# A change to a kernel

A Trainium2 kernel in raw Bass. Each change is traced through the code before it is run; then its result is given, and at the end why.

## The inputs

From the reference program:

~~~python
D_MODEL = 1024
BATCH = 1
SEQ = 256
DEPTH = 2
N_MEM = 256
EPS = 1e-6
DA_HEADS = 8
DA_HEAD_DIM = 64
DA_V_DIM = 2 * DA_HEAD_DIM
DA_WIDTH = DA_HEADS * DA_V_DIM
DA_QK_COLS = DA_HEADS * 2 * DA_HEAD_DIM
DA_LAMBDA_STD = 0.1
Q_BLOCK = 128
SSM_EXPAND = 2
SSM_INNER = SSM_EXPAND * D_MODEL
SSM_HEAD_DIM = 64
SSM_HEADS = SSM_INNER // SSM_HEAD_DIM
SSM_GROUPS = 4
SSM_STATE = 128
SSM_CONV = 5
SSM_CHUNK = 128
SSM_BC_COLS = SSM_GROUPS * SSM_STATE
SSM_CONV_CH = SSM_INNER + 2 * SSM_BC_COLS
SSM_DT_COLS = 2 * SSM_HEADS
DT_MIN = 0.001
DT_MAX = 0.1
XA_HEADS = 4
XA_HEAD_DIM = D_MODEL // XA_HEADS
XA_WIDTH = XA_HEADS * XA_HEAD_DIM
N_BRANCH = 3
GATE_COLS = N_BRANCH * D_MODEL
IN_SIZES = (DA_QK_COLS, DA_QK_COLS, DA_WIDTH, SSM_INNER, SSM_CONV_CH, SSM_DT_COLS, XA_WIDTH, GATE_COLS)
IN_COLS = sum(IN_SIZES)
BRANCH_IN = DA_WIDTH + SSM_INNER + XA_WIDTH
FFN_HIDDEN = -(-8 * D_MODEL // (3 * 256)) * 256
kernel_name = "hybrid_diffattn_bimamba2_memxattn_encoder"
~~~

The reference program's inputs, by name, type and shape:

~~~text
x: float32 [1, 256, 1024]
mem: float32 [1, 256, 1024]
mix_norm_g: float32 [2, 1024]
w_in: float32 [2, 1024, 12352]
da_lambda_q1: float32 [2, 64]
da_lambda_k1: float32 [2, 64]
da_lambda_q2: float32 [2, 64]
da_lambda_k2: float32 [2, 64]
da_subln_g: float32 [2, 128]
ssm_conv_w: float32 [2, 5, 3072]
ssm_conv_b: float32 [2, 3072]
ssm_dt_bias: float32 [2, 2, 32]
ssm_A_log: float32 [2, 2, 32]
ssm_D: float32 [2, 32]
ssm_norm_g: float32 [2, 2048]
mem_norm_g: float32 [2, 1024]
w_mem_kv: float32 [2, 1024, 2048]
w_branch: float32 [2, 4096, 1024]
w_out: float32 [2, 1024, 1024]
ffn_norm_g: float32 [2, 1024]
w_ffn_in: float32 [2, 1024, 5632]
w_ffn_out: float32 [2, 2816, 1024]
final_norm_g: float32 [1024]
~~~

## The kernel

This version passes the check below. Parts that the changes do not touch are left out, as marked.

~~~python
import math
from contextlib import ExitStack
import concourse.bass as bass
from concourse import mybir
F32 = mybir.dt.float32
F32R = mybir.dt.float32r
BF16 = mybir.dt.bfloat16
U32 = mybir.dt.uint32
ACT = mybir.ActivationFunctionType
ALU = mybir.AluOpType
AX = mybir.AxisListType
P = 128
D = 1024
T = 256
NT = T // P
KT = D // P
# ... lines 17 to 25 left out
FFN = 2816
FT = FFN // P
# ... lines 28 to 34 left out
RING = 4
LOOKAHEAD = 3
UT = 2
UC = 512
# ... lines 39 to 42 left out
def layer_groups():
# ... lines 44 to 46 left out
    g += [("k", 1, 4, "T"), ("v", 1, 4, "N"), ("xbc", 2, 4, "T"), ("z", 3, 4, "N"), ("z", 0, 4, "N")]
    g += [("z", 1, 4, "N"), ("gate0", 0, 4, "N"), ("z", 2, 4, "N"), ("br0", 0, 4, "N"), ("xbc", 3, 4, "T")]
    g += [("gate0", 1, 4, "N"), ("br0", 1, 4, "N"), ("gate2", 0, 4, "N"), ("br2", 0, 4, "N"), ("gate2", 1, 4, "N")]
# ... lines 50 to 56 stand in the diff
FIRST_UNIT = [sum(x[2] for x in GROUPS[:i]) for i in range(len(GROUPS))]
UNITS = sum(x[2] for x in GROUPS)
NGROUPS = len(GROUPS)
UNIT_GROUP = [i for i, x in enumerate(GROUPS) for _ in range(x[2])]
assert UNITS % RING == 0 and NGROUPS % 2 == 0
GI = {(x[0], x[1]): i for i, x in enumerate(GROUPS)}
N_FFN = FT // 2
CONV_ORDER = (4, 5, 0, 1, 2, 3)
DA_BANK = (3, 3, 3, 3)
XS_BANK = (0, 1, 0, 1, 0, 0, 0, 0)
SSM_BANK = (0, 1, 0, 1, 0, 1, 2, 3)
def layer_plan():
    plan = {engine: {} for engine in ("sp", "pe", "act", "dve", "pool")}
    def put(u, engine, kind, i=0):
        plan[engine].setdefault(u, []).append((kind, i))
    def first(kind, b):
        return FIRST_UNIT[GI[kind, b]]
    late = {("q", 0): 1, ("z", 0): 2, ("k", 1): 1, ("z", 2): 1, ("v", 0): 2, ("xbc", 1): 1, ("z", 3): 2}
    for g, (kind, b, units, _) in enumerate(GROUPS):
        if kind == "mk":
            put(FIRST_UNIT[g] + units + 1, "dve", "mk", g)
        if kind in ("mv", "xq", "q", "k", "v", "xbc", "z", "gate0", "gate1", "gate2"):
# ... lines 79 to 188 left out
    u = first("ffn", 0)
    put(u, "pe", "ffn_turn", 1)
    put(u, "act", "ffn_high", 1)
    put(u, "dve", "ffn_low", 1)
    put(u + 1, "dve", "ffn_sum")
# ... lines 194 to 199 stand in the diff
    put(u + 7, "dve", "mem_rstd")
    for b in range(4):
        put(u + 9 + 2 * b, "pe", "mem_turn", b)
        put(u + 10 + 2 * b, "act", "mem_high", b)
        put(u + 10 + 2 * b, "dve", "mem_low", b)
    put(first("down", 1) + 9, "dve", "fin_bias")
    return plan
PLAN = layer_plan()
def pool_splits(u):
# ... lines 209 to 215 stand in the diff
          side_uses):
    ctx = ExitStack()
    with ctx:
        def sb(name, cols, dtype=F32):
            return ctx.enter_context(nc.sbuf_tensor(name, [P, cols], dtype))
# ... lines 221 to 227 stand in the diff
        with nc.sbuf_tensor("actLf", [P, 32 * T], F32) as actLf:
            pass
        actL_t = sb("actL", 32 * T, F32R)
        raw_t = sb("w_raw", RING * UT * UC)
        wH_t, wL_t = sb("wH", RING * UT * UC, F32R), sb("wL", RING * UT * UC, F32R)
        regA, regB, scr = sb("regA", 6144), sb("regB", 6144), sb("scr", 6400)
        dts = sb("dts", 5 * P)
        aH_t, aL_t = sb("aH", P, F32R), sb("aL", P, F32R)
# ... lines 236 to 238 left out
        ident = sb("ident", P)
        upR, loR, onesR = (sb(n, P, F32R) for n in ("upR", "loR", "onesR"))
        cs_rows = nc.dram_tensor("cs_rows", (NT, 2 * SH, P), F32, kind="Internal").ap()
        small = sb("small", 96)
        gmem = sb("gmem", 8 * DEPTH)
        junk = sb("junk", UC, BF16)
        slopes = sb("slopes", 2 * P, BF16)
# ... lines 246 to 252 stand in the diff
        wL = wL_t[:, :].rearrange("p (s k c) -> p s k c", s=RING, k=UT)
        DA_A, SSM_A, XA_A, MEM_A, MRG_A = 0, 8, 24, 24, 0
        mkT, mvN, xqT = v3(actHf[:, T * (SSM_A + 8):T * (SSM_A + 16)], KT), v3(regA[:, 2048:4096], NT), v3(regA[:, 4096:6144], KT)
# ... lines 256 to 264 left out
        rdiag, rstd = v3(regB[:, 2048:2304], NT), regB[:, 2304:2560]
# ... lines 266 to 277 left out
        cb = [scr[:, 2560:3072], scr[:, 3072:3584]]
        cbprod = v3(regA[:, 4096:5120], SG)
        csT = scr[:, 4624:4752]
        ytmp = scr[:, 0:512]
        xsd = [scr[:, 512:1024], scr[:, 1024:1536]]
        xw = [regA[:, 5632:6144], scr[:, 1536:2048]]
# ... lines 284 to 289 stand in the diff
        dt_e, dt_u, dt_x, dt_l, dt_c = (scr[:, P * i:P * (i + 1)] for i in range(5))
        dtT = scr[0:64, 640:896]
        ones = onesR[:, :].bitcast(F32)
# ... lines 293 to 302 left out
        rs = [small[:, 40 + 4 * i:44 + 4 * i] for i in range(2)]
        nl = [small[:, 48 + 2 * i:50 + 2 * i] for i in range(2)]
        ss, sr = small[:, 56:64], small[:, 64:72]
# ... lines 306 to 312 stand in the diff
        raw_in = [sem(f"raw_in{s}") for s in range(RING)]
        h_done = [sem(f"h_done{s}") for s in range(RING)]
        l_done = [sem(f"l_done{s}") for s in range(RING)]
        unit_used = [sem(f"unit_used{s}") for s in range(RING)]
        psum_free = [sem(f"psum_free{i}") for i in range(2)]
        side_free = [sem(f"side_free{i}") for i in range(4)]
        tri_ready, ident_ready, ones_ready = sem("tri_ready"), sem("ident_ready"), sem("ones_ready")
        par_turned, lam_sum, lam_exp = (sem(n) for n in ("par_turned", "lam_sum", "lam_exp"))
        mem_diag, mem_bcast, mem_turned, mem_h, mem_ready, mem_std = (sem(n) for n in (
            "mem_diag", "mem_bcast", "mem_turned", "mem_h", "mem_ready", "mem_std"))
        x_half = sem("x_half")
        sq_done, sum_done, std_done, hn_done, h_turned, hh_done, h_ready = (sem("norm_" + n) for n in (
            "sq", "sum", "std", "scaled", "turned", "h", "ready"))
        f_turned, f_high, f_ready, f_sq, f_sum, f_std, f_diag, f_row = (sem("ffn_" + n) for n in (
            "turned", "h", "ready", "sq", "sum", "std", "diag", "row"))
        sp_pace, pe_pace = sem("sp_pace"), sem("pe_pace")
        xa_sc, xa_max, xa_exp, xa_p, xa_turned, xa_copied, xa_pv, xa_h, xa_y = (sem("xa_" + n) for n in (
            "sc", "max", "exp", "p", "turned", "copied", "pv", "h", "y"))
        da_sc, da_max, da_exp, da_att, da_turned, da_copied, da_pv, da_sd, da_n, da_yt, da_h, da_y = (
            sem("da_" + n) for n in ("sc", "max", "exp", "att", "turned", "copied", "pv", "sd", "n",
                                     "yt", "h", "y"))
        conv_done, silu_done, xs_turned, xs_ready = (sem(n) for n in (
            "conv_done", "silu_done", "xs_turned", "xs_ready"))
        dt_copied, dt_turned, dt_abs, dt_exp, dt_u1, dt_ln, a_ready, cs_done, cs_sub, cs_exp, dt_ready = (sem(n) for n in (
            "dt_copied", "dt_turned", "dt_abs", "dt_exp", "dt_u1", "dt_ln", "a_ready", "cs_done", "cs_sub", "cs_exp", "dt_ready"))
        cb_done, cb_ready, diff_done, exp_done, m_done, diag_done = (sem("ssm_" + n) for n in (
            "cb", "cb_ready", "diff", "exp", "m", "diag"))
        rowf_in = [sem(f"rowf_in{b}") for b in range(len(RF))]
        rowb_in = [sem(f"rowb_in{b}") for b in range(len(RB))]
        cst_turned, cst_copied, cst_stored, log_done = (sem(n) for n in (
            "cst_turned", "cst_copied", "cst_stored", "dt_log"))
        base_ready, fwd_done = sem("dt_base"), sem("ssm_fwd")
        slope_ready = sem("slope_ready")
        prod_done, cbdiag_done, dgain_done = sem("cb_prod"), sem("cb_diag"), sem("d_gain")
        xw_done, off_done, xsd_done, y_done, sd_done, n_done, yt_done, gh_done, ssm_y = (
# ... lines 348 to 355 stand in the diff
        w_in_v = w_in.rearrange("l (k p) c -> l p k c", p=P)
        w_kv_v = w_mem_kv.rearrange("l (k p) c -> l p k c", p=P)
        w_br_v = w_branch.rearrange("l (k p) c -> l p k c", p=P)
# ... lines 359 to 361 left out
        def cols(view, lay, k, col, n=UC):
            return view[lay, :, k:k + UT, col:col + n]
        def unit_source(lay, g, c):
# ... lines 365 to 372 left out
            if kind in ("out", "outb"):
                return cols(w_out_v, lay, k + (4 if kind == "outb" else 0), UC * b)
            if kind.startswith("br"):
                first = {"br0": 0, "br1": 8, "br2": 24}[kind]
                return cols(w_br_v, lay, first + k, UC * b)
            col = {"xq": XQ0, "q": DA_Q, "k": DA_K, "v": DA_V, "xbc": XBC0, "z": Z0, "gate0": GATE0,
                   "gate1": GATE0 + D, "gate2": GATE0 + 2 * D}[kind]
# ... lines 380 to 385 stand in the diff
            return lay * (NGROUPS // 2) + g // 2 + 2
        def wait_full(eng, lay, g):
            u = FIRST_UNIT[g] + GROUPS[g][2] - 1
            eng.wait_ge(unit_used[u % RING], use(lay, u) + 2)
        def wait_evacuated(eng, lay, kind, b):
            g = GI[kind, b]
            eng.wait_ge(psum_free[g % 2], used_after(lay, g))
        def each_step(engine, unit_fn, evac_fn, step_fn):
            u = 0
            while u < UNITS:
                g = UNIT_GROUP[u]
                c = u - FIRST_UNIT[g]
                unit_fn(u, g, c)
                if c == GROUPS[g][2] - 1:
                    evac_fn(g)
                for step in PLAN[engine].get(u, []):
                    step_fn(*step)
                u += 1
# ... lines 404 to 409 left out
        def _(sp):
# ... lines 411 to 414 left out
            def load(lay, u):
# ... lines 416 to 422 left out
                sp.wait_ge(l_done[slot], n + 1)
                sp.sem_inc(sp_pace, 1)
                if kind == "ffn":
                    dst = raw[:, slot].rearrange("p k (s c) -> p k s c", s=2)
# ... lines 427 to 429 left out
                elif kind == "dt":
                    dst = raw[:, slot].rearrange("p k c -> p (k c)")[:, 0:256].rearrange("p (k c) -> p k c", k=4)
                    sp.dma_start(dst, w_in_v[lay, :, 4 * c:4 * c + 4, DT0:DT0 + 64]).then_inc(raw_in[slot], 32)
                else:
                    src = unit_source(lay + u // UNITS, g, c)
                    sp.dma_start(raw[:, slot], src).then_inc(raw_in[slot], 32)
# ... lines 436 to 446 left out
            for lay in range(DEPTH):
                def step(lay, kind, i):
                    if kind == "mem_load" and lay < DEPTH - 1:
                        sp.wait_ge(y_done, 8 * lay + 8)
                        sp.sem_inc(sp_pace, 1)
                        for part in range(2):
                            load_mem(part)
                    elif kind == "rows":
                        g, c, hf = tick(i)
                        if i == 0:
                            sp.wait_ge(cst_stored, 16 * lay + 16)
                            sp.wait_ge(xa_pv, XH * lay + XH)
                        elif i >= len(RF):
                            sp.wait_ge(diff_done, 16 * lay + i - len(RF) + 1)
                        if i == 1:
                            sp.sem_inc(sp_pace, 1)
                            sp.wait_ge(cbdiag_done, lay + 1)
                        elif i >= len(RB):
                            sp.wait_ge(diag_done, 16 * lay + i - len(RB) + 1)
                        sp.sem_inc(sp_pace, 1)
                        q = slice(HPG * g + 4 * hf, HPG * g + 4 * hf + 4)
                        sp.dma_start(RF[i % len(RF)], cs_rows[c, q, :].partition_broadcast(P)
                                     ).then_inc(rowf_in[i % len(RF)], 16)
                        q = slice(SH + HPG * g + 4 * hf, SH + HPG * g + 4 * hf + 4)
                        sp.dma_start(RB[i % len(RB)], cs_rows[c, q, :].partition_broadcast(P)
                                     ).then_inc(rowb_in[i % len(RB)], 16)
                each_step("sp", lambda u, g, c: load(lay, u + LOOKAHEAD), lambda g: None, lambda *s: step(lay, *s))
            sp.wait_ge(hid_ready, N_FFN * DEPTH)
# ... lines 475 to 479 left out
        def _(pe):
            side = [0, 0, 0, 0]
            def take(lay, bank):
                pe.wait_ge(side_free[bank], lay * side_uses[bank] + side[bank] + 1)
                side[bank] += 1
            def mm(o, l, r, first, last):
                return nc.tensor.matmul(o, l, r, start=first, stop=last, skip_group_check=True)
# ... lines 487 to 517 left out
            def wait_operand(lay, kind, b, c):
# ... lines 519 to 532 left out
                elif kind == "outb" and b == 0:
                    pe.wait_ge(mrg_ready, 4 * lay + c + 3)
                elif kind == "down" and b == 0:
                    pe.wait_ge(hid_ready, N_FFN * lay + c + 1)
# ... lines 537 to 542 stand in the diff
                wait_operand(lay, kind, b, c)
                pe.wait_ge(h_done[slot], use(lay, u) + 1)
                aH_, aL_, a0 = operand(kind)
                first_unit, last_unit = c == 0 and kind != "outb", c == units - 1 and kind != "out"
                if layout == "T":
                    for m in range(4):
                        for kk in range(UT):
                            k = a0 + UT * c + kk
                            w_h = wH[:, slot, kk, P * m:P * (m + 1)]
                            o = dst[:, T * m:T * (m + 1)]
                            new = first_unit and kk == 0
                            mm(o, w_h, aH_[:, k, :], new and m % 2 == 0, False)
                            mm(o, w_h, aL_[:, k, :], False, False)
                    pe.wait_ge(l_done[slot], use(lay, u) + 2)
                    for m in range(4):
# ... lines 558 to 563 stand in the diff
                    for t in range(NT):
                        for kk in range(UT):
                            k = a0 + UT * c + kk
                            a_h, a_l = aH_[:, k, P * t:P * (t + 1)], aL_[:, k, P * t:P * (t + 1)]
                            o = dst[:, UC * t:UC * (t + 1)]
                            mm(o, a_h, wH[:, slot, kk, :], False, False)
                            mm(o, a_l, wH[:, slot, kk, :], False, False)
# ... lines 571 to 573 left out
                elif layout == "N":
# ... lines 575 to 582 left out
                    pe.wait_ge(l_done[slot], use(lay, u) + 2)
# ... lines 584 to 588 left out
                else:
# ... lines 590 to 592 left out
                    pe.wait_ge(l_done[slot], use(lay, u) + 2)
# ... lines 594 to 600 left out
            def step(lay, kind, i):
# ... lines 602 to 613 left out
                elif kind == "mrg_turn":
                    pe.wait_ge(mrg_sum, 2 * lay + i + 1)
                    for b in range(2 * i, 2 * i + 2):
                        take(lay, b)
                        turn(S[b], lambda t, k: mrg[:, t, P * (2 * b + k):P * (2 * b + k + 1)]).then_inc(mrg_turned, 1)
                elif kind == "ffn_turn":
                    pe.wait_ge(x_half, 4 * lay + 3 + i)
                    for b in range(2 * i, 2 * i + 2):
# ... lines 622 to 631 stand in the diff
                        mem_turn(lay, i)
                elif kind == "mem_row":
                    take(lay, 0)
                    pe.wait_ge(mem_diag, lay + 1)
                    for t in range(NT):
                        ins = mm(S[0][:, P * t:P * (t + 1)], ones, mdiag[:, t, :], True, True)
# ... lines 638 to 698 left out
                elif kind == "da_out":
                    bank = DA_BANK[i]
# ... lines 701 to 707 left out
                elif kind == "xs_turn":
                    bank = XS_BANK[i]
# ... lines 710 to 716 left out
                elif kind == "dt_turn":
                    take(lay, 1)
                    pe.wait_ge(dt_copied, lay + 1)
                    pe.sem_inc(pe_pace, 1)
# ... lines 721 to 724 left out
                elif kind == "dt_sums":
# ... lines 726 to 734 left out
                    mm(S[0][:, P:2 * P], onesR[:, :], aL_t[:, :], False, True).then_inc(cs_done, 1)
# ... lines 736 to 754 left out
                elif kind == "off":
# ... lines 756 to 759 left out
                    mm(S[3][:, :], cb[i // 2 % 2][:, P * (2 - c):P * (3 - c)], xw[i % 2], True, True).then_inc(off_done, 1)
                elif kind == "diag":
                    g, c, hf = tick(i)
                    bank = 1 + i // 2 % 2
# ... lines 764 to 772 left out
                elif kind == "ssm_turn":
                    g, c = i // 2, i % 2
                    bank = SSM_BANK[i]
# ... lines 776 to 787 left out
        def _(act):
# ... lines 789 to 791 left out
            for v in (conv_b, mix_norm_g, ffn_norm_g, ssm_norm_g):
                src = v.rearrange("l (c q) -> (l c) q", q=P)
                act.dma_start(prm[at:at + src.shape[0], 2, :], src).then_inc(par_in, 16)
                at += src.shape[0]
            act.dma_start(prm[112:114, 2, :], subln_g).then_inc(par_in, 16)
            for s in range(RING):
                act.sem_inc(unit_used[s], 1)
            act.sem_inc(x_half, 2)
# ... lines 800 to 813 left out
            def evac(lay, g):
                kind, b = GROUPS[g][:2]
                pair = g % 2
                src = PS[pair]
                if kind in ("xq", "q", "k"):
                    wait_full(act, lay, g)
                    dst = xqT[:, 4 * b:4 * b + 4, :] if kind == "xq" else (qT if kind == "q" else kT)[b]
                    nc.scalar.copy(dst, v3(src[:, :], 4)).then_inc(psum_free[pair], 1)
                elif kind == "v":
                    wait_full(act, lay, g)
                    nc.scalar.copy(vN[b], v3(src[:, :], NT)).then_inc(psum_free[pair], 1)
                elif kind == "mv":
                    act.wait_ge(mem_diag, lay + 1)
                    wait_full(act, lay, g)
                    for t in range(NT):
                        ins = nc.scalar.activation(mvN[:, t, UC * b:UC * (b + 1)], src[:, UC * t:UC * (t + 1)], ACT.Copy,
                                                   scale=mr[:, t:t + 1])
                    ins.then_inc(psum_free[pair], 1)
                elif kind == "xbc":
                    wait_full(act, lay, g)
                    n = CONV_ORDER.index(b)
                    if n > 0:
                        act.wait_ge(conv_done, 6 * lay + n)
                    nc.scalar.copy(cin[:, :, 2:2 + T], v3(src[:, :], 4))
                    for j in range(4):
                        t = 4 * b + j
                        q = CONV_T * 2 + t
                        ins = nc.scalar.activation(conv_tile(n)[:, j, :], src[:, T * j:T * (j + 1)], ACT.Identity,
                                                   bias=p_cb[:, t:t + 1], scale=p_cw[:, q:q + 1])
                    ins.then_inc(psum_free[pair], 1)
                elif kind == "z":
                    act.wait_ge(da_pv, HEADS * lay + HALF) if b < 2 else act.wait_ge(da_sc, HEADS * lay + HEADS)
                    wait_full(act, lay, g)
                    nc.scalar.activation(zN[:, :, UC * b:UC * (b + 1)], v3(src[:, :], NT),
                                         ACT.Silu).then_inc(psum_free[pair], 1)
                elif kind.startswith("gate"):
                    wait_full(act, lay, g)
                    before = sum(x[0].startswith("br") for x in GROUPS[:g])
                    if before and kind + str(b) != "gate11":
# ... lines 853 to 864 stand in the diff
                nc.scalar.activation(mtmp[:, D * t:D * (t + 1)], memN[:, t, :], ACT.Square,
                                     accum_out=ms[:, t:t + 1])
# ... lines 867 to 888 left out
            def step(lay, kind, i):
                if kind == "evac":
                    evac(lay, i)
                elif kind == "norm_square":
                    act.wait_ge(x_in, 16)
                    for h in range(2):
                        act.wait_ge(x_half, 4 * lay + 1 + h)
# ... lines 896 to 911 left out
                        high_turned(b, p_ffn).then_inc(f_high, 1)
                    square_half(i).then_inc(f_sq, 1)
# ... lines 914 to 919 stand in the diff
                            mem_square(lay, t)
                        mem_root()
# ... lines 922 to 924 left out
                elif kind == "xa_exp":
# ... lines 926 to 934 left out
                    ins.then_inc(side_free[b], 1)
                    act.drain().then_inc(xa_exp, 1)
                elif kind == "xa_copy":
                    act.wait_ge(xa_turned, XH * lay + i + 1)
                    nc.scalar.copy(attT, v3(S[2][:, :], 2)).then_inc(side_free[2], 1)
                    act.drain().then_inc(xa_copied, 1)
                elif kind == "xa_high":
                    act.wait_ge(xa_pv, XH * lay + i + 1)
                    nc.scalar.copy(actH[:, XA_A + 2 * i:XA_A + 2 * i + 2, :], v3(S[3][:, :], 2)).then_inc(xa_h, 1)
                elif kind == "da_exp":
# ... lines 945 to 950 left out
                    for q in range(4):
# ... lines 952 to 955 left out
                        if q % 2 == 1:
                            ins.then_inc(side_free[q // 2], 1)
# ... lines 958 to 960 left out
                elif kind == "da_copy":
                    act.wait_ge(da_turned, HEADS * lay + i + 1)
                    nc.scalar.copy(attT, v3(S[2][:, :], 2)).then_inc(side_free[2], 1)
                    act.drain().then_inc(da_copied, 1)
                elif kind == "da_head":
# ... lines 966 to 970 left out
                    ins.then_inc(side_free[2], 1)
# ... lines 972 to 987 left out
                elif kind == "xs_copy":
                    b, t = i // 2, i % 2
                    act.wait_ge(xs_turned, 8 * lay + i + 1)
                    bank = XS_BANK[i]
                    nc.scalar.copy(xsN[b][:, t, :], S[bank][:, :]).then_inc(side_free[bank], 1)
                    act.drain().then_inc(xs_ready, 1)
                elif kind == "dt_copy":
                    g = GI["dt", 0]
                    wait_full(act, lay, g)
                    nc.scalar.copy(dtT, PS[g % 2][0:64, 0:T]).then_inc(psum_free[g % 2], 1)
# ... lines 998 to 1009 left out
                elif kind == "cs_store":
                    act.wait_ge(cst_turned, lay + 1)
                    nc.scalar.copy(csT, S[1][:, 0:P]).then_inc(side_free[1], 1)
# ... lines 1013 to 1015 left out
                elif kind == "cb_rows":
# ... lines 1017 to 1020 left out
                    nc.scalar.copy(cb[i % 2], S[0][:, :]).then_inc(side_free[0], 1)
# ... lines 1022 to 1060 left out
            act.dma_start(xN, x.rearrange("b (t p) d -> p (b t) d", p=P)).then_inc(x_in, 16)
            act.wait_ge(row_in, 16 * ROW_LOADS)
            nc.scalar.activation(rows3[:, :, 64:128], rows3[:, :, 64:128], ACT.Exp)
            act.wait_ge(lam_sum, 1)
            nc.scalar.activation(lam4, lam4, ACT.Exp)
            act.drain().then_inc(lam_exp, 1)
# ... lines 1067 to 1077 stand in the diff
            act.wait_ge(fin_bias, 1)
            for t in range(NT):
                act.wait_ge(fin_x, t + 1)
                nc.scalar.activation(squares[2 + t], xN[:, t, UC:2 * UC], ACT.Square, accum_out=xss[:, 2 + t:3 + t])
# ... lines 1082 to 1085 left out
            nc.scalar.activation(fin[:, 1, 0:UC], fin[:, 1, 0:UC], ACT.Copy, scale=xr[:, 1:2]).then_inc(fin_first, 1)
# ... lines 1087 to 1090 left out
        def _(pool):
# ... lines 1092 to 1108 left out
            def split_l(lay, u):
# ... lines 1110 to 1115 left out
                nc.gpsimd.tensor_tensor(wL[:, slot].rearrange("p k c -> p (k c)")[:, q],
                                        raw[:, slot].rearrange("p k c -> p (k c)")[:, q],
                                        wH[:, slot].rearrange("p k c -> p (k c)")[:, q].bitcast(F32),
                                        ALU.subtract).then_inc(l_done[slot], 1)
            def step(lay, kind, i):
                g, c = i // 2, i % 2
                if kind == "weigh":
                    pool.wait_ge(xs_ready, 8 * lay + 2 * g + 2)
                    if i == 0:
                        pool.wait_ge(dt_ready, lay + 1)
                    elif i == 1:
                        pool.wait_ge(da_turned, HEADS * lay + HEADS)
                    else:
                        pool.wait_ge(off_done, 8 * lay + i - 1)
                    q = 64 * (1 - c) + SH * (1 - c) + HPG * g
                    nc.gpsimd.tensor_tensor(v3(xw[i % 2], HPG), v3(xsN[g][:, 1 - c, :], HPG),
                                            wgt[:, q:q + HPG].unsqueeze(2).broadcast_to([P, HPG, DH]),
                                            ALU.mult).then_inc(xw_done, 1)
                elif kind == "skip":
                    if i == 0:
                        pool.wait_ge(dgain_done, lay + 1)
                        pool.wait_ge(da_turned, HEADS * lay + HEADS - 1)
                    elif i == 1:
                        pool.wait_ge(da_turned, HEADS * lay + HEADS)
                    else:
                        pool.wait_ge(y_done, 8 * lay + i - 1)
                    nc.gpsimd.tensor_tensor(v3(xsd[i % 2], HPG), v3(xsN[g][:, c, :], HPG),
                                            dgain[:, SH * c + HPG * g:SH * c + HPG * (g + 1)].unsqueeze(2)
                                            .broadcast_to([P, HPG, DH]),
                                            ALU.mult).then_inc(xsd_done, 1)
            for u in range(LOOKAHEAD):
                split_l(0, u)
            for lay in range(DEPTH):
                def group_end(g):
                    kind, b = GROUPS[g][:2]
                    if kind == "br2":
                        pool.wait_ge(br_done, 2 * lay + b + 1)
                        q = mrg[:, :, UC * b:UC * (b + 1)]
                        nc.gpsimd.tensor_tensor(q, q, v3(sg, NT), ALU.add)
                        pool.drain().then_inc(sg_used, 1)
                each_step("pool", lambda u, g, c: split_l(lay, u + LOOKAHEAD), group_end, lambda *s: step(lay, *s))
        @block.vector
        def _(dve):
            v = nc.vector
            for s in range(RING):
                dve.sem_inc(l_done[s], 1)
            for i in range(4):
                dve.sem_inc(side_free[i], 1)
            dve.sem_inc(psum_free[0], 1)
            def split_l(lay, u):
# ... lines 1166 to 1171 left out
                v.tensor_tensor(wL[:, slot].rearrange("p k c -> p (k c)")[:, q],
                                raw[:, slot].rearrange("p k c -> p (k c)")[:, q],
                                wH[:, slot].rearrange("p k c -> p (k c)")[:, q].bitcast(F32),
                                ALU.subtract).then_inc(l_done[slot], 1)
            def low(out_l, full, high, scale=None):
                if scale is None:
                    return v.tensor_tensor(out_l, full, high.bitcast(F32), ALU.subtract)
                return v.scalar_tensor_tensor(out_l, full, scale, high.bitcast(F32), ALU.mult, ALU.subtract)
            def gains(g, n, width):
                return g.unsqueeze(2).broadcast_to([P, n, width])
            def params(lay):
                if lay == 0:
                    dve.wait_ge(par_turned, 1)
                    v.tensor_copy(v3(par[:, 0:256], 2)[:, :, 0:120], v3(S[1][:, 0:256], 2)[:, :, 0:120])
                    v.tensor_copy(par[:, 256:370], S[1][:, 256:370]).then_inc(side_free[1], 1)
# ... lines 1187 to 1206 left out
            def mem_split(n, b, g):
# ... lines 1208 to 1212 left out
                ins.then_inc(side_free[b], 1)
                dve.drain().then_inc(mem_ready, 1)
            def evac(lay, g):
                kind, b = GROUPS[g][:2]
                pair = g % 2
                src = PS[pair]
                cols = slice(UC * b, UC * (b + 1))
                if kind.startswith("br"):
                    gate = GI["gate" + kind[2], b]
                    sig = sg1[b] if kind == "br1" else sg
                    dve.wait_ge(psum_free[gate % 2], used_after(lay, gate))
                    wait_full(dve, lay, g)
                    if kind == "br0":
                        v.scalar_tensor_tensor(mrg[:, :, cols], v3(sg, NT), 1.0, v3(src[:, :], NT), ALU.add,
                                               ALU.mult)
                        dve.drain().then_inc(psum_free[pair], 1)
                        dve.drain().then_inc(sg_used, 1)
                    else:
                        v.scalar_tensor_tensor(v3(sig, NT), v3(sig, NT), 1.0, v3(src[:, :], NT), ALU.add, ALU.mult
                                               ).then_inc(psum_free[pair], 1)
                        if kind == "br2":
                            dve.drain().then_inc(br_done, 1)
                        else:
                            dve.drain()
                            v.tensor_tensor(mrg[:, :, cols], mrg[:, :, cols], v3(sig, NT), ALU.add)
                            dve.drain().then_inc(sg_used, 1)
                            dve.drain().then_inc(mrg_sum, 1)
                elif kind == "out":
                    dve.sem_inc(psum_free[pair], 1)
                elif kind == "down" and b == 1 and lay == DEPTH - 1:
                    for t in range(NT):
                        if t == 0:
# ... lines 1245 to 1273 stand in the diff
            def low_turned(b, gain, ready):
                for k in range(2):
                    q = 2 * b + k
                    ins = low(hL[:, q, :], S[b][:, T * k:T * (k + 1)], hH[:, q, :], gain[:, q:q + 1])
                ins.then_inc(side_free[b], 1)
                dve.drain().then_inc(ready, 1)
            def step(lay, kind, i):
# ... lines 1281 to 1295 left out
                elif kind == "mrg_low":
                    for b in range(2 * i, 2 * i + 2):
                        q = slice(MRG_A + 2 * b, MRG_A + 2 * b + 2)
                        dve.wait_ge(mrg_h, 4 * lay + b + 1)
                        low(actL[:, q, :], v3(S[b][:, :], 2), actH[:, q, :], 0.5).then_inc(side_free[b], 1)
# ... lines 1301 to 1308 left out
                elif kind == "ffn_diag":
# ... lines 1310 to 1312 left out
                    for t in range(NT):
                        v.tensor_scalar(rdiag[:, t, :], ident[:, :], xr[:, t:t + 1], None, ALU.mult)
                    dve.drain().then_inc(f_diag, 1)
                elif kind == "mem_rstd":
                    if lay < DEPTH - 1:
                        mem_rstd(lay)
# ... lines 1319 to 1324 stand in the diff
                    dve.drain().then_inc(fin_bias, 1)
                    dve.wait_ge(fin_in, 16)
                    v.tensor_tensor(fin[:, :, 0:UC], xN[:, :, 0:UC], gB[:, 0:UC].unsqueeze(1).broadcast_to([P, NT, UC]),
                                    ALU.mult)
                elif kind == "mem_row":
                    dve.wait_ge(mem_bcast, lay + 1)
                    v.tensor_copy(mrow, S[0][:, 0:T]).then_inc(side_free[0], 1)
                    dve.drain()
                elif kind == "mk":
                    b = GROUPS[i][1]
                    wait_full(dve, lay, i)
                    v.tensor_tensor(mkT[:, 4 * b:4 * b + 4, :], v3(PS[i % 2][:, :], 4),
                                    mrow.unsqueeze(1).broadcast_to([P, 4, T]), ALU.mult).then_inc(psum_free[i % 2], 1)
                elif kind == "xa_max":
# ... lines 1339 to 1342 left out
                    v.tensor_scalar(nmx[b][:, 0:2], mx[b][:, 0:2], -1.0 / 16.0, None, ALU.mult).then_inc(xa_max, 1)
# ... lines 1344 to 1352 left out
                elif kind == "xa_low":
                    dve.wait_ge(xa_h, XH * lay + i + 1)
                    q = slice(XA_A + 2 * i, XA_A + 2 * i + 2)
                    low(actL[:, q, :], v3(S[3][:, :], 2), actH[:, q, :]).then_inc(side_free[3], 1)
                    dve.drain().then_inc(xa_y, 1)
                elif kind == "da_max":
# ... lines 1359 to 1363 left out
                    v.tensor_scalar(nmx[b], mx[b], -0.125, None, ALU.mult).then_inc(da_max, 1)
# ... lines 1365 to 1381 left out
                elif kind == "da_low":
                    dve.wait_ge(da_h, 4 * lay + i + 1)
                    q = slice(DA_A + 2 * i, DA_A + 2 * i + 2)
                    bank = DA_BANK[i]
                    low(actL[:, q, :], v3(S[bank][:, :], 2), actH[:, q, :], p_sub).then_inc(side_free[bank], 1)
# ... lines 1387 to 1401 left out
                elif kind == "dt_in":
                    dve.wait_ge(dt_turned, lay + 1)
                    bias = r_dtb.unsqueeze(1).broadcast_to([P, NT, 64])
                    v.tensor_tensor(v3(dt_x, NT), v3(S[1][:, 0:P], NT), bias, ALU.add).then_inc(side_free[1], 1)
# ... lines 1406 to 1417 left out
                elif kind == "dt_out":
# ... lines 1419 to 1428 left out
                    low(aL_t[:, :], aN, aH_t[:, :]).then_inc(a_ready, 1)
                elif kind == "dt_cs":
# ... lines 1431 to 1435 left out
                    v.tensor_tensor(wgt, S[0][:, P:2 * P], cs, ALU.subtract).then_inc(side_free[0], 1)
# ... lines 1437 to 1445 left out
                elif kind == "cb_prod":
                    dve.wait_ge(silu_done, 6 * lay + 2)
                    dve.wait_ge(xa_pv, XH * lay + XH)
                    v.tensor_tensor(cbprod, BT, CT, ALU.mult).then_inc(prod_done, 1)
                elif kind == "d_gain":
# ... lines 1451 to 1455 left out
                    ins.then_inc(side_free[3], 1)
                    dve.drain()
                    v.tensor_tensor(v3(dgain, NT), v3(dgain, NT), r_D.unsqueeze(1).broadcast_to([P, NT, SH]),
                                    ALU.add).then_inc(dgain_done, 1)
# ... lines 1460 to 1479 left out
                elif kind == "join":
# ... lines 1481 to 1485 left out
                    dve.drain().then_inc(side_free[3], 1)
                    dve.wait_ge(diag_done, 16 * lay + 2 * i + 2)
                    bank = 1 + i % 2
                    v.tensor_tensor(ytmp, ytmp, S[bank][:, :], ALU.add)
                    dve.drain().then_inc(side_free[bank], 1)
# ... lines 1491 to 1509 left out
                elif kind == "ssm_low":
                    g, c = i // 2, i % 2
                    bank = SSM_BANK[i]
# ... lines 1513 to 1518 left out
                    ins.then_inc(side_free[bank], 1)
# ... lines 1520 to 1529 left out
            dve.drain().then_inc(psum_free[1], 1)
            dve.sem_inc(gain_ready, 1)
# ... lines 1532 to 1548 left out
            for lay in range(DEPTH):
                v.tensor_scalar(nlam2[:, lay:lay + 1], nlam2[:, lay:lay + 1], -lambda_init(lay), None, ALU.add)
            dve.drain()
            for lay in range(DEPTH):
# ... lines 1553 to 1567 stand in the diff
                v.reciprocal(xr[:, t:t + 1], xsum[:, t:t + 1])
                dve.drain().then_inc(fin_rstd, 1)
                done = slice(0, D) if t == 0 else slice(UC, D)
                v.tensor_scalar(fin[:, t, done], fin[:, t, done], xr[:, t:t + 1], None, ALU.mult).then_inc(fin_second, 1)
# ... lines 1572 to 1589 left out
~~~

## The check

Each version is built for the chip and then run in the instruction-level simulator with its race detector on. The run must end, and the outputs must be finite and agree with the reference within bounds. A version can fail by a data race, a semaphore race, a deadlock, NaN or inf, wrong values, a read of memory that it has not written, or a refusal by the build. The simulator fills memory that was never written with NaN and refuses most reads of bytes that still belong to an earlier tile.

## Change 1, to the kernel above

~~~diff
--- before.py
+++ after.py
@@ -50,7 +50,7 @@
     g += [("br2", 1, 4, "N")]
     g += [("gate1", nb, 4, "N") for nb in range(2)] + [("br1", nb, 8, "N") for nb in range(2)]
     g += [("out", nb, 2, "N") for nb in range(2)] + [("outb", nb, 2, "N") for nb in range(2)]
-    g += [("ffn", b, 4, "T") for b in range(FT // 2)]
+    g += [("ffn", b, 4, "T" if b == 0 else "C") for b in range(FT // 2)]
     g += [("down", nb, FT // UT, "N") for nb in range(2)]
     return g
 GROUPS = layer_groups()
@@ -194,6 +194,15 @@
     put(u + 2, "act", "ffn_root")
     put(u + 2, "dve", "ffn_diag")
     put(u + 3, "pe", "ffn_row")
+    for b in range(N_FFN):
+        u = first("ffn", b) + 4
+        if b:
+            put(u, "act", "hid_corr", b)
+        put(u, "dve", "hid_sum", b)
+        put(u + 1, "act", "hid_silu", b)
+        put(u + 2, "dve", "hid_mult", b)
+        put(u + 3, "act", "hid_high", b)
+        put(u + 3, "dve", "hid_low", b)
     u = first("down", 0)
     put(u, "sp", "mem_load")
     put(u + 6, "act", "mem_stats")
@@ -209,7 +218,7 @@
     u %= UNITS
     mixing = FIRST_UNIT[GI["xbc", 5]] <= u < FIRST_UNIT[GI["gate1", 1]]
     return u % 2 == 1 and u >= 2 * RING and not mixing
-SIDE_USES = [30, 26, 29, 22]
+SIDE_USES = [30, 27, 31, 23]
 PAR_LOADS, ROW_LOADS = 6, 7
 def build(nc, x, mem, mix_norm_g, w_in, lq1, lk1, lq2, lk2, subln_g, conv_w, conv_b, dt_bias, A_log, D_skip,
           ssm_norm_g, mem_norm_g, w_mem_kv, w_branch, w_out, ffn_norm_g, w_ffn_in, w_ffn_out, final_norm_g, out,
@@ -221,7 +230,7 @@
         def sem(name):
             return ctx.enter_context(nc.semaphore(name))
         xN_t = sb("xN", NT * D)
-        hH_t, hL_t = sb("hH", KT * T, F32R), sb("hL", KT * T, F32R)
+        hHL_t = sb("hHL", KT * 2 * T, F32R)
         with nc.sbuf_tensor("actHf", [P, 32 * T], F32) as actHf:
             pass
         actH_t = sb("actH", 32 * T, F32R)
@@ -246,7 +255,8 @@
         def v3(ap, n):
             return ap.rearrange("p (a b) -> p a b", a=n)
         xN = v3(xN_t[:, :], NT)
-        hH, hL = v3(hH_t[:, :], KT), v3(hL_t[:, :], KT)
+        hHL = hHL_t[:, :].rearrange("p (k s t) -> p k s t", k=KT, s=2)
+        hH, hL = hHL[:, :, 0, :], hHL[:, :, 1, :]
         actH, actL = v3(actH_t[:, :], 32), v3(actL_t[:, :], 32)
         raw = raw_t[:, :].rearrange("p (s k c) -> p s k c", s=RING, k=UT)
         wH = wH_t[:, :].rearrange("p (s k c) -> p s k c", s=RING, k=UT)
@@ -284,6 +294,7 @@
         sg = scr[:, 5120:6144]
         sg1 = [sg, scr[:, 0:1024]]
         hid = scr[:, 0:512]
+        gate, gate_corr, up_corr = sg[:, 0:512], sg[:, 512:1024], scr[:, 512:1024]
         gB = scr[:, 1024:2048]
         dtv, aN, cs, eo, wgt = (dts[:, P * i:P * (i + 1)] for i in range(5))
         lnd, dgain = aN, aN[:, 0:NT * SH]
@@ -306,7 +317,8 @@
         s4, r4 = small[:, 72:76], small[:, 76:80]
         xsum, xr, xss = small[:, 80:82], small[:, 82:84], small[:, 84:88]
         PS = [ctx.enter_context(nc.psum_tensor(f"PS{i}", [P, 1024], F32)) for i in range(2)]
-        S = [ctx.enter_context(nc.psum_tensor(f"S{i}", [P, 512], F32)) for i in range(4)]
+        SS = ctx.enter_context(nc.psum_tensor("S", [P, 2048], F32))
+        S = [SS[:, 512 * i:512 * (i + 1)] for i in range(4)]
         par_in, row_in, x_in, stored = (sem(n) for n in ("par_in", "row_in", "x_in", "stored"))
         mem_in = [sem(f"mem_in{part}") for part in range(2)]
         gain_in, gain_turned, gain_ready = (sem("mem_gain_" + n) for n in ("in", "turned", "ready"))
@@ -348,8 +360,8 @@
             sem("ssm_" + n) for n in ("xw", "off", "xsd", "y", "sd", "n", "yt", "gh", "out"))
         sg_used, br_done = sem("sg_used"), sem("br_done")
         mrg_sum, mrg_turned, mrg_h, mrg_ready = (sem("mrg_" + n) for n in ("sum", "turned", "h", "ready"))
-        gate_scaled, gate_done, up_done, hid_h, hid_ready = (sem(n) for n in (
-            "gate_scaled", "gate_done", "up_done", "hid_h", "hid_ready"))
+        corr_out, gate_scaled, gate_done, hid_done, hid_h, hid_ready = (sem(n) for n in (
+            "corr_out", "gate_scaled", "gate_done", "hid_done", "hid_h", "hid_ready"))
         down_half = sem("down_half")
         fin_in, fin_sq, fin_bias, fin_x, fin_std, fin_rstd, fin_first, fin_second = (sem("fin_" + n) for n in (
             "in", "sq", "bias", "x", "std", "rstd", "first", "second"))
@@ -380,6 +392,8 @@
             return cols(w_in_v, lay, k, col + UC * b)
         def use(lay, u):
             return lay * (UNITS // RING) + u // RING
+        def halves(ap):
+            return ap.rearrange("p (m s t) -> p m s t", m=2, s=2)
         def past_end(lay, u):
             return lay == DEPTH - 1 and u >= UNITS
         def used_after(lay, g):
@@ -537,6 +551,9 @@
             def unit(lay, u, g, c):
                 kind, b, units, layout = GROUPS[g]
                 slot, pair = u % RING, g % 2
+                if kind == "ffn" and b in (1, 2) and c == 0:
+                    for bank in (2 * pair, 2 * pair + 1):
+                        take(lay, bank)
                 dst = PS[pair]
                 if c == 0 and kind != "outb":
                     pe.wait_ge(psum_free[pair], lay * (NGROUPS // 2) + g // 2 + 1)
@@ -558,6 +575,17 @@
                         for kk in range(UT):
                             w_l = wL[:, slot, kk, P * m:P * (m + 1)]
                             ins = mm(dst[:, T * m:T * (m + 1)], w_l, aH_[:, a0 + UT * c + kk, :], False,
+                                     last_unit and kk == UT - 1)
+                elif layout == "C":
+                    banks = [dst[:, 0:512], dst[:, 512:1024], S[2 * pair], S[2 * pair + 1]]
+                    for m in range(4):
+                        for kk in range(UT):
+                            mm(v3(banks[m], 2), wH[:, slot, kk, P * m:P * (m + 1)], hHL[:, UT * c + kk, :, :],
+                               first_unit and kk == 0, False)
+                    pe.wait_ge(l_done[slot], use(lay, u) + 2)
+                    for m in range(4):
+                        for kk in range(UT):
+                            ins = mm(banks[m][:, 0:T], wL[:, slot, kk, P * m:P * (m + 1)], hH[:, UT * c + kk, :], False,
                                      last_unit and kk == UT - 1)
                 elif kind == "down" and b == 1 and last_unit and lay == DEPTH - 1:
                     pe.wait_ge(l_done[slot], use(lay, u) + 2)
@@ -622,10 +650,10 @@
                         take(lay, b)
                         turn(S[b], lambda t, k: xN[:, t, P * (2 * b + k):P * (2 * b + k + 1)]).then_inc(f_turned, 1)
                 elif kind == "ffn_row":
-                    take(lay, 0)
+                    take(lay, 2)
                     pe.wait_ge(f_diag, lay + 1)
                     for t in range(NT):
-                        ins = mm(S[0][:, P * t:P * (t + 1)], ones, rdiag[:, t, :], True, True)
+                        ins = mm(S[2][:, P * t:P * (t + 1)], ones, rdiag[:, t, :], True, True)
                     ins.then_inc(f_row, 1)
                 elif kind == "mem_turn":
                     if lay < DEPTH - 1:
@@ -853,12 +881,6 @@
                         act.wait_ge(sg_used, 6 * lay + before)
                     tile = sg1[b] if kind == "gate1" else sg
                     nc.scalar.activation(tile, src[:, :], ACT.Tanh, scale=0.5).then_inc(psum_free[pair], 1)
-            def hidden(lay, g, tile):
-                n = N_FFN * lay + (g - GI["ffn", 0])
-                act.wait_ge(gate_scaled, n + 1)
-                nc.scalar.activation(sg[:, 0:512], sg[:, 0:512], ACT.Silu).then_inc(gate_done, 1)
-                act.wait_ge(up_done, n + 1)
-                nc.scalar.copy(actH_t[:, tile], hid).then_inc(hid_h, 1)
             def mem_square(n, t):
                 for part in range(2):
                     act.wait_ge(mem_in[part], 16 if n is None else 16 * (n + 2))
@@ -914,6 +936,19 @@
                 elif kind == "ffn_root":
                     act.wait_ge(f_sum, lay + 1)
                     nc.scalar.activation(xsum, xsum, ACT.Sqrt, bias=eps, scale=1.0 / D).then_inc(f_std, 1)
+                elif kind == "hid_corr":
+                    g = GI["ffn", i]
+                    pair = g % 2
+                    wait_full(act, lay, g)
+                    nc.scalar.copy(v3(gate_corr, 2), halves(PS[pair][:, :])[:, :, 1, :])
+                    nc.scalar.copy(v3(up_corr, 2), halves(SS[:, 1024 * pair:1024 * (pair + 1)])[:, :, 1, :]
+                                   ).then_inc(corr_out, 1)
+                elif kind == "hid_silu":
+                    act.wait_ge(gate_scaled, N_FFN * lay + i + 1)
+                    nc.scalar.activation(gate, gate, ACT.Silu).then_inc(gate_done, 1)
+                elif kind == "hid_high":
+                    act.wait_ge(hid_done, N_FFN * lay + i + 1)
+                    nc.scalar.copy(actH_t[:, 2 * i * T:(2 * i + 2) * T], hid).then_inc(hid_h, 1)
                 elif kind == "mem_stats":
                     if lay < DEPTH - 1:
                         for t in range(NT):
@@ -1067,11 +1102,7 @@
             for lay in range(DEPTH):
                 def unit(u, g, c):
                     split_h(lay, u + LOOKAHEAD)
-                def group_end(g):
-                    kind, b = GROUPS[g][:2]
-                    if kind == "ffn":
-                        hidden(lay, g, slice(2 * b * T, (2 * b + 2) * T))
-                each_step("act", unit, group_end, lambda *s: step(lay, *s))
+                each_step("act", unit, lambda g: None, lambda *s: step(lay, *s))
             nc.scalar.activation(xsum[:, 0:1], eps, ACT.Sqrt)
             act.wait_ge(x_half, 4 * DEPTH + 1)
             square_half(0).then_inc(fin_sq, 1)
@@ -1245,29 +1276,22 @@
                             dve.wait_ge(down_half, 1)
                         else:
                             wait_full(dve, lay, g)
-                        v.tensor_tensor(xN[:, t, cols], xN[:, t, cols], src[:, UC * t:UC * (t + 1)], ALU.add)
+                        v.scalar_tensor_tensor(xN[:, t, cols], src[:, UC * t:UC * (t + 1)], xr[:, t:t + 1], xN[:, t, cols],
+                                               ALU.mult, ALU.add)
                         dve.drain().then_inc(fin_x, 1)
                         v.tensor_tensor(fin[:, t, cols], xN[:, t, cols], gB[:, cols], ALU.mult)
-                elif kind in ("outb", "down"):
+                elif kind == "down":
+                    wait_full(dve, lay, g)
+                    for t in range(NT):
+                        ins = v.scalar_tensor_tensor(xN[:, t, cols], src[:, UC * t:UC * (t + 1)], xr[:, t:t + 1],
+                                                     xN[:, t, cols], ALU.mult, ALU.add)
+                    ins.then_inc(psum_free[pair], 1)
+                    dve.drain().then_inc(x_half, 1)
+                elif kind == "outb":
                     wait_full(dve, lay, g)
                     v.tensor_tensor(xN[:, :, cols], xN[:, :, cols], v3(src[:, :], NT), ALU.add
                                     ).then_inc(psum_free[pair], 1)
                     dve.drain().then_inc(x_half, 1)
-            def hidden(lay, g, tile):
-                pair = g % 2
-                n = N_FFN * lay + (g - GI["ffn", 0])
-                r2 = rstd.unsqueeze(1).broadcast_to([P, 2, T])
-                wait_full(dve, lay, g)
-                v.tensor_tensor(v3(sg[:, 0:512], 2), v3(PS[pair][:, 0:512], 2), r2, ALU.mult)
-                dve.drain().then_inc(gate_scaled, 1)
-                v.tensor_tensor(v3(hid, 2), v3(PS[pair][:, 512:1024], 2), r2, ALU.mult).then_inc(psum_free[pair], 1)
-                dve.drain()
-                dve.wait_ge(gate_done, n + 1)
-                v.tensor_tensor(hid, hid, sg[:, 0:512], ALU.mult)
-                dve.drain().then_inc(up_done, 1)
-                dve.wait_ge(hid_h, n + 1)
-                low(actL_t[:, tile], hid, actH_t[:, tile]).then_inc(hid_ready, 1)
-                dve.drain()
             def sum_halves(done):
                 v.tensor_tensor(xsum, xss[:, 0:2], xss[:, 2:4], ALU.add)
                 dve.drain().then_inc(done, 1)
@@ -1319,6 +1343,39 @@
                 elif kind == "mem_low":
                     if lay < DEPTH - 1:
                         mem_split(lay, i, gmem[:, 8 * (lay + 1):8 * (lay + 2)])
+                elif kind == "hid_sum":
+                    g = GI["ffn", i]
+                    pair = g % 2
+                    r2 = rstd.unsqueeze(1).broadcast_to([P, 2, T])
+                    if i == 0:
+                        dve.wait_ge(f_row, lay + 1)
+                        v.tensor_copy(rstd, S[2][:, 0:T]).then_inc(side_free[2], 1)
+                        dve.drain()
+                        wait_full(dve, lay, g)
+                        v.tensor_tensor(v3(gate, 2), v3(PS[pair][:, 0:512], 2), r2, ALU.mult)
+                        dve.drain().then_inc(gate_scaled, 1)
+                        v.tensor_copy(hid, PS[pair][:, 512:1024]).then_inc(psum_free[pair], 1)
+                    else:
+                        dve.wait_ge(corr_out, (N_FFN - 1) * lay + i)
+                        v.tensor_tensor(v3(gate, 2), halves(PS[pair][:, :])[:, :, 0, :], v3(gate_corr, 2), ALU.add)
+                        dve.drain()
+                        v.tensor_tensor(v3(gate, 2), v3(gate, 2), r2, ALU.mult)
+                        dve.drain().then_inc(gate_scaled, 1)
+                        v.tensor_tensor(v3(hid, 2), halves(SS[:, 1024 * pair:1024 * (pair + 1)])[:, :, 0, :],
+                                        v3(up_corr, 2), ALU.add).then_inc(psum_free[pair], 1)
+                        if i >= N_FFN - 2:
+                            dve.drain()
+                            for bank in (2 * pair, 2 * pair + 1):
+                                dve.sem_inc(side_free[bank], 1)
+                elif kind == "hid_mult":
+                    dve.wait_ge(gate_done, N_FFN * lay + i + 1)
+                    v.tensor_tensor(hid, hid, gate, ALU.mult)
+                    dve.drain().then_inc(hid_done, 1)
+                elif kind == "hid_low":
+                    tile = slice(2 * i * T, (2 * i + 2) * T)
+                    dve.wait_ge(hid_h, N_FFN * lay + i + 1)
+                    low(actL_t[:, tile], hid, actH_t[:, tile]).then_inc(hid_ready, 1)
+                    dve.drain()
                 elif kind == "fin_bias" and lay == DEPTH - 1:
                     dve.wait_ge(fin_sq, 1)
                     v.tensor_scalar(s4[:, 0:2], xss[:, 0:2], 1.0 / D, EPS, ALU.mult, ALU.add)
@@ -1553,15 +1610,7 @@
                 def unit(u, g, c):
                     split_l(lay, u + LOOKAHEAD)
                 def group_end(g):
-                    kind, b = GROUPS[g][:2]
-                    if kind == "ffn":
-                        if b == 0:
-                            dve.wait_ge(f_row, lay + 1)
-                            v.tensor_copy(rstd, S[0][:, 0:T]).then_inc(side_free[0], 1)
-                            dve.drain()
-                        hidden(lay, g, slice(2 * b * T, (2 * b + 2) * T))
-                    else:
-                        evac(lay, g)
+                    evac(lay, g)
                 each_step("dve", unit, group_end, lambda *s: step(lay, *s))
             for t in range(NT):
                 dve.wait_ge(fin_std, t + 1)
~~~

### Trace

1. Hunks in order.
- GROUPS: ffn 0 keeps layout "T", ffn 1..10 become "C".
- Plan: hid_corr, hid_sum, hid_silu, hid_mult, hid_high and hid_low at first(ffn b)+4..+7.
- SIDE_USES: [30,26,29,22] becomes [30,27,31,23].
- hH and hL become views of one hHL tile.
- gate, gate_corr and up_corr are views of sg and scr.
- S[0..3] become slices of one PSUM tensor SS.
- corr_out and hid_done are new; up_done goes. `halves` is new.
- PE: takes for ffn 1 and 2, the "C" matmuls, ffn_row moved from S[0] to S[2].
- ACT and DVE: `hidden` removed, the new steps added.
- down evacuation multiplies by xr.
- DVE group_end only calls evac.

2. Space. hHL is 8*2*256 columns, equal to the two old tiles. PSUM: PS 2 x 4 KiB plus SS 8 KiB is 16 KiB, the full size. S[i] starts at 2 KiB multiples, so each is one bank.

3. Group parity. Thirteen groups end an even list, so ffn 0 has odd g, pair 1. ffn 1 has pair 0 (S0,S1), ffn 2 pair 1 (S2,S3), ffn 9 pair 0, ffn 10 pair 1.

4. Side counts. Bank 0: 30-1 (ffn_row) +1 (ffn 1) = 30. Bank 1: 27. Bank 2: 29+1+1 = 31. Bank 3: 23. These match SIDE_USES. Frees: rstd copy increments side_free[2]; `if i >= N_FFN - 2` covers 9 and 10, once for each pair. The sem_inc follows a drain, and the Trainium skill's PSUM page names a drain as the place where the engine is idle. Each take thus has one free.

5. Does reuse of S by ffn 3..10 without a take race? ffn 3 c=0 waits psum_free[0], which hid_sum 1 increments on its last PSUM read, the SS one; the PS read was drained before. ACT's reads precede through corr_out. Closed. Down 0 (pair 0) waits for hid_sum 9's increment. mem_turn 0 at down0+9 waits side_free[0].

6. "C" arithmetic. For m, `mm(v3(banks[m], 2), wH..., hHL[:, k, :, :])` writes 2 x 256 = 512 columns, one bank. start at kk=0 of unit 0 covers the whole bank, so its bits are cleared and set once. wL times hH lands in columns 0:256, the s=0 half. Result: s=0 holds wH*hH + wL*hH, s=1 holds wH*hL. m=0,1 are gate in PS; m=2,3 are up in SS. halves(...)[:, :, 0, :] and [:, :, 1, :] fit. The s=1 half never gets stop; last_mm has no observable effect on the chip, and mm passes skip_group_check=True.

7. Engine rules. hid_sum adds one PSUM operand to one SBUF operand. ACT copies PSUM to SBUF. The down form has one PSUM tensor, a [P,1] scalar and xN in SBUF. All legal.

8. Is up without rstd correct? Old: silu(gate*r)*up*r. New: hid lacks r, down is linear per token, and `src * xr[:, t]` restores it. ffn_diag builds rdiag from xr, so xr holds the same per-token factor. Next printed write of xr is the final loop, after both down groups; a next layer's norm needs both halves of x first, and DVE issues it after evac. outb keeps its plain add. Values hold.

9. Progress. DVE at first(b)+4 waits corr_out = 10*lay+i; ACT at the same position waits for full ffn b, which PE reaches from units already split. PE needs psum_free only at +8. hid_ready for down c=10 comes from hid_low 10 at down0+3; PE needs it at down0+10. ffn_row: take(2) after ffn_low 1, f_diag from +2, DVE waits f_row at +4. No cycle.

10. Corrections. hid_corr b+1 overwrites gate_corr after ACT met gate_scaled b, after the drained read. It overwrites up_corr after ACT met hid_done b, drained behind that read. gate is rewritten by DVE after its own drained mult. hid is rewritten after hid_low, which waited hid_h and drained.

11. Does hid_mult see hid? For i < 9, hid_sum ends with the hid write carrying only psum_free, with no drain. hid_mult waits gate_done, and its source gate_scaled was raised before the hid write, so this wait does not cover it. Between them DVE passes units +5 and +6, splitting +8 and +9; pool_splits gives odd units to Pool, so one even unit is a DVE subtract. The Trainium skill's VectorE page says that one intervening DVE operation removes the stale same-engine read. On the chip this closes; whether the detector accepts it no printed line shows. For i=9,10 there is a drain.

12. Late tail. hid_low 10 moves to down0+3 while ACT's mem_stats stays at down0+6, writing mtmp. Could mtmp cover hid? Its definition is left out, so nothing is concluded. rstd is read at down0 by hid_sum 10; mem_load's target is also left out.

13. Removed waits: up_done is replaced by hid_done, f_row and wait_full move into hid_sum 0, and evac(ffn) falls through all branches harmlessly. ffn_high and ffn_low write hHL through strided slices of the same shape.

14. Weighing: counts, values and progress agree. The riskiest access is hid_mult's read of hid, held by the split instruction in between; a data race report there is the main alternative. The mem_stats distance is second. A pass is the more likely forecast.

Verdict before the run: it passes the check (chance of passing: 66 in 100).

### Result

The version failed with a data race.

~~~text
RaceCondition: Single-core race (core 0)
READ(scr) without proper synchronization with prior op WRITE(scr) which is DVE instruction #541, but this READ is only synchronized with DVE instructions through #540.
Prior Instruction I-15157 : DVE TensorCopy out=[dt.float32@scr_set:[[6400, 128], [1, 512]]] in=[dt.float32@PS1_set+512:[[1024, 128], [1, 512]]]  update:S[psum_free1]++1
Current Instruction I-15161 : DVE TensorTensor wait:S[gate_done]>=1 out=[dt.float32@scr_set:[[6400, 128], [1, 512]]] in=[dt.float32@scr_set:[[6400, 128], [1, 512]], dt.float32@scr_set+5120:[[6400, 128], [1, 512]]] op=AluOpType.mult 
Prior Instruction Traceback:
  File
~~~

## Trying a fix

Step 11 named this pair: I-15157 is hid_sum 0's tensor_copy into hid (PS1, DVE #541), I-15161 hid_mult's read, covered only through #540. The detector does not accept the intervening split. A drain in hid_mult serves both undrained branches. The traceback is cut.

~~~diff
--- before.py
+++ after.py
@@ -1369,4 +1369,5 @@
                                 dve.sem_inc(side_free[bank], 1)
                 elif kind == "hid_mult":
+                    dve.drain()
                     dve.wait_ge(gate_done, N_FFN * lay + i + 1)
                     v.tensor_tensor(hid, hid, gate, ALU.mult)
~~~

The drain stands after every hid_sum write of hid and before the multiply, so all eleven blocks in both layers are covered. It changes no count, tile or cross-engine order, and DVE already drains in this way elsewhere. The remaining risk is a second fault that the first one hid: the reuse of S by ffn 3 to 10, the late tail beside mem_stats, or the xr scaling in down. The printed waits cover the first and third. Chance of passing: 82 in 100.

The patched version passed the check.

The run confirms that a drain between `hid_sum`'s write of `hid` and `hid_mult`'s read ends the race; the patched version was not run on a chip. It cures the fault and keeps the whole change. For i = 9 and 10 it drains again after the drain that `hid_sum` already has, a little more order than the read needs.

## Why change 1 failed

The message says that the multiply's read is synchronized with DVE only through #540, and the `hid` write is #541. `gate_done` follows `gate_scaled`, which a drain raised before that write, and no drain or wait between the write and the read covers it. The split that DVE runs between them did not extend the order. The replaced `hidden` had `dve.drain()` between its first write of `hid` and the `gate_done` wait.

On a chip, the Trainium skill's VectorE page measured that one intervening DVE operation removes the stale read. By `pool_splits`, one of the two units split between the steps is even and goes to DVE. Harm is therefore unlikely, but that is a measurement, not a guarantee (not run).

The trace in hindsight. Step 11 found the exact pair and said that no printed line shows whether the detector accepts the split. Its "On the chip this closes" says more than a measurement supports, and the check is a race detector, which a chip measurement does not answer for. Step 14 ranked this as the main alternative, yet still forecast a pass.

The diff offered the evidence. In the new code `gate` gets a drain before its second use, and `hid_mult` drains before `hid_done`. Among these intermediate writes by DVE, the `hid` write for i = 0 to 8 stands out without one.

Step 13 is incomplete as well: it accounts for the removed waits but does not list the drain that went with `hidden`. Steps 3 and 4, on group parity and side counts, hold. The `mem_stats` placement that step 12 left open also stands in the patched version, which passed.

To carry over. When a fused routine is split into scheduled steps, list its drains along with its waits. For each same-engine write then read, check that between them lies a drain, or a wait for a signal raised once the write is complete, since the detector did not count the intervening work here.
